# A change to a kernel

A Trainium2 kernel in raw Bass. Each change is traced through the code before it is run; then its result is given, and at the end why.

## The inputs

From the reference program:

~~~python
D_MODEL = 1024
BATCH = 1
SEQ = 256
DEPTH = 2
N_MIXERS = 2
N_META = 16
RMS_EPS = 1e-6
RET_HEADS = 4
RET_QK_DIM = D_MODEL // RET_HEADS
RET_V_DIM = 2 * D_MODEL // RET_HEADS
RET_CHUNK = 128
ROPE_BASE = 10000.0
LRU_WIDTH = D_MODEL
LRU_BLOCKS = 4
LRU_BLOCK_W = LRU_WIDTH // LRU_BLOCKS
LRU_C = 8.0
LRU_CONV_W = 4
LRU_CONV_LEFT = 2
FFN_HIDDEN = 3 * D_MODEL
FFN_CONV_W = 3
FFN_CONV_LEFT = 1
N_RET = (DEPTH + 1) // 2
N_LRU = DEPTH // 2
kernel_name = "hybrid_retention_rglru_convffn_encoder"
_drawn_inputs = setup_inputs
def setup_inputs(seed: int = 0) -> dict:
    key = jax.random.key(seed)
    ks = jax.random.split(key, 20)
    D, R, F, NB, bw = D_MODEL, LRU_WIDTH, FFN_HIDDEN, LRU_BLOCKS, LRU_BLOCK_W
    nrm = jax.random.normal
    a0 = jax.random.uniform(ks[12], (N_LRU, 2, R), jnp.float32, 0.9, 0.999)
    p = a0 ** (1.0 / LRU_C)
    lam = jnp.log(p) - jnp.log1p(-p)
    return {
        "x": nrm(ks[0], (BATCH, SEQ, D), jnp.float32),
        "meta_tokens": nrm(ks[1], (N_META, D), jnp.float32),
        "norm_gains": 1.0 + 0.05 * nrm(ks[2], (DEPTH, 4, D), jnp.float32),
        "ret_w_in": nrm(ks[3], (N_RET, D, 6 * D), jnp.float32) * D ** -0.5,
        "ret_w_out": nrm(ks[4], (N_RET, 2 * D, D), jnp.float32) * (2 * D) ** -0.5,
        "lru_w_in": nrm(ks[5], (N_LRU, D, 2 * R), jnp.float32) * D ** -0.5,
        "lru_conv_w": nrm(ks[6], (N_LRU, LRU_CONV_W, R), jnp.float32) * LRU_CONV_W ** -0.5,
        "lru_conv_b": 0.01 * nrm(ks[7], (N_LRU, R), jnp.float32),
        "lru_w_a": nrm(ks[8], (N_LRU, 2, NB, bw, bw), jnp.float32) * bw ** -0.5,
        "lru_b_a": 0.01 * nrm(ks[9], (N_LRU, 2, R), jnp.float32),
        "lru_w_i": nrm(ks[10], (N_LRU, 2, NB, bw, bw), jnp.float32) * bw ** -0.5,
        "lru_b_i": 0.01 * nrm(ks[11], (N_LRU, 2, R), jnp.float32),
        "lru_lambda": lam,
        "lru_w_out": nrm(ks[13], (N_LRU, R, D), jnp.float32) * R ** -0.5,
        "ffn_w_in": nrm(ks[14], (DEPTH, D, 2 * F), jnp.float32) * D ** -0.5,
        "ffn_conv_w": nrm(ks[15], (DEPTH, FFN_CONV_W, 2 * F), jnp.float32) * FFN_CONV_W ** -0.5,
        "ffn_conv_b": 0.01 * nrm(ks[16], (DEPTH, 2 * F), jnp.float32),
        "ffn_w_out": nrm(ks[17], (DEPTH, F, D), jnp.float32) * F ** -0.5,
    }
def setup_inputs(seed=0):
    import zlib
    import numpy as np
    out = dict(_drawn_inputs(seed))
    spreads = {}
    factors = {'lru_b_a': 45.412, 'lru_b_i': 27.139, 'ffn_conv_b': 3.056}
    for name, (base, spread) in spreads.items():
        noise = np.random.default_rng([zlib.crc32(name.encode()), seed]).standard_normal(out[name].shape)
        drawn = base * np.exp(spread * noise) if base else spread * noise
        out[name] = __import__('jax').numpy.asarray(drawn.astype(out[name].dtype))
    for name, factor in factors.items():
        out[name] = (out[name] * factor).astype(out[name].dtype)
    return out
~~~

## The kernel

This version passes the check below. Parts that the changes do not touch are left out, as marked.

~~~python
from contextlib import ExitStack
import concourse.bass as bass
from concourse import mybir
import numpy as np
F32 = mybir.dt.float32
F16 = mybir.dt.float16
ALU = mybir.AluOpType
ACTF = mybir.ActivationFunctionType
AX_X = mybir.AxisListType.X
P = 128
BANK = 512
EPS = 1e-6
W_SCALE = 2.0 ** 6
A_SCALE = 2.0 ** 4
UNSCALE = 1.0 / (W_SCALE * A_SCALE)
D = 1024
SEQ = 256
META = 16
T = SEQ + META
DT = D // P
HEADS = 4
FFN = 3 * D
FT = FFN // P
# ... lines 24 to 29 left out
HEAD_V = 2 * D // HEADS
DECAY_W = 2 * P + T
BLOCK = 32
TURNED = (0, 1, 3)
TOK_BLOCKS = -(-T // BLOCK)
PART_BLOCKS = -(-(T - 96) // BLOCK)
KC = 8
CW = 512
# ... lines 38 to 62 left out
SPLIT = T - 96
NORM_BASE = (0, DT, 3 * DT, 5 * DT)
PARTS = (slice(0, SPLIT), slice(SPLIT, T))
# ... lines 66 to 71 left out
ESTIMATE = {which: n + 1 for n, which in enumerate(_order)}
# ... lines 73 to 84 left out
def build(nc, tokens, gains, lru_pars, ffn_pars, chunks, ident, rope, decay, out):
    ctx = ExitStack()
    with ctx:
# ... lines 88 to 101 left out
        y_hi = sb("y_hi", [P, FT, T], F16)
        y_lo = sb("y_lo", [P, FT, T], F16)
        ident_sb = sb("ident_sb", [P, 2 * P])
        ones_sb = sb("ones_sb", [P, P])
# ... lines 106 to 112 left out
        rs0 = sb("rs0", [P, T])
        rs1 = sb("rs1", [P, T])
        roots = sb("roots", [P, T + TOK_BLOCKS * BLOCK])
        rs = roots[:, T:]
        rs_in = roots[:, 0:T]
        sq_sum = sb("sq_sum", [P, T])
        tok_part = rs1[:, BLOCK:BLOCK + TOK_BLOCKS]
# ... lines 120 to 146 left out
        osq = sq[:, 0:4, :]
# ... lines 148 to 199 left out
        ps = ctx.enter_context(nc.psum_tensor("ps", [P, 8, BANK], F32))
        X, Y = 0, 4
        GATE_SET = [X, Y, X, Y, Y, X, Y, X]
        STAT = X
        STAT_IN = [Y + 3, Y + 3, Y + 3, X + 3]
        STAT_AT = BANK - BLOCK
        HEAD_BANKS = [(X, Y), (Y, X), (X, Y), (Y, X)]
        FULL = [X, Y]
        PART_BANK = [(Y, X), (X, Y)]
# ... lines 209 to 284 left out
        sum_o = sem("sum_o")
        o_turned = sem("o_turned")
        part_turned = sem("part_turned")
        gn_up = sem("gn_up")
# ... lines 289 to 342 left out
        def _(sp):
# ... lines 344 to 373 left out
            for c in range(1, FFN0_IN):
# ... lines 375 to 377 left out
                if c == 1:
                    sp.dma_start(rope_sb[:], rope).then_inc(table_landed, 16)
                    sp.dma_start(ident_sb[:], ident).then_inc(ident_landed, 16)
# ... lines 381 to 410 left out
        def _(act):
            def prep(c, q, i=0):
                act.wait_ge(w_landed[c % 2][q // 2], landed(c) + 32 * i)
                if c in (GW0, GW1):
                    act.wait_ge(fylo_made, FFN_CHUNKS)
                elif c == GT0:
                    act.wait_ge(w_used, used(ffn_out(0, 2 * FFN_OUT_K - 2)))
                elif c == XR1:
                    act.wait_ge(w_used, used(FFN0_IN))
                elif c == FFN1_IN + 1:
                    act.wait_ge(w_used, used(LRU_OUT + 1))
                elif c == LRU_OUT + 1:
                    act.wait_ge(w_used, used(XR1))
                elif c >= 2 and c not in elsewhere:
                    act.wait_ge(w_used, freed(c, q) + 2 * SUB * i)
                act.activation(part(0, c, q), flat(stage, c, q), ACTF.Copy, scale=W_SCALE).then_inc(whi_made, 1)
            def estimate(bank, t0, up, n_up, n, times=1.0):
                act.wait_ge(up, n_up)
                if n > 1:
                    act.wait_ge(rs_made, n - 1)
                act.activation(rs0[:, t0:T], ps[:, bank, t0:T], ACTF.Abs_reciprocal_sqrt, scale=times,
                               bias=eps_sb[:, 0:1]).then_inc(rs_est, 1)
            def estimate_blocks(bank, up, n_up, n, size, at=0, blocks=TOK_BLOCKS):
                act.wait_ge(up, n_up)
                if n > 1:
                    act.wait_ge(rs_made, n - 1)
                act.activation(rs0[:, 0:blocks], ps[:, bank, at:at + blocks], ACTF.Abs_reciprocal_sqrt,
                               scale=1.0 / size, bias=eps_sb[:, 0:1]).then_inc(rs_est, 1)
# ... lines 439 to 443 left out
            def norm_input(i, t0):
                for first, count in ((0, 1), (1, 1), (2, 1), (3, 1), (4, 2), (6, 2)):
                    act.wait_ge(h_new, (i - 1) * DT + first + count)
# ... lines 447 to 483 left out
            def out_square(c, i, half, n, t0, q=SUB - 1):
# ... lines 485 to 488 left out
                bank = FULL[i] if i < 2 else (X, Y)[half]
# ... lines 490 to 512 left out
            def join_first(c):
# ... lines 514 to 517 left out
                estimate_blocks(PART_BANK[0][0], ms_up, MEAN[("post", 0, 0)], ESTIMATE[("post", 0, 0)], D, BANK // 2,
                                PART_BLOCKS)
# ... lines 520 to 578 left out
            def head_y(h):
                act.wait_ge(y_raw, h + 1)
                act.activation(y_hi[:, 4 * h:4 * h + 4, :], oT, ACTF.Copy).then_inc(yhi_made, 1)
            def head_squares(h):
                bank = HEAD_BANKS[h][0]
                act.wait_ge(o_up, h + 1)
                for n in range(4):
                    last = act.activation(osq[:, n, :], ps[:, bank + n, 0:T], ACTF.Square, scale=1.0 / A_SCALE ** 2)
                last.then_inc(o_sq, 1)
            for h in range(HEADS):
# ... lines 589 to 621 left out
                if h:
                    v_copy()
                    prep(c + 4, 0)
                    estimate_blocks(HEAD_BANKS[h][0] + 3, gn_up, h, ESTIMATE[("head", h - 1)], HEAD_V)
# ... lines 626 to 634 left out
                act.wait_ge(g_out, h + 1)
                act.activation(gT, gT, ACTF.Silu, scale=-0.5 * UNSCALE).then_inc(g_silu, 1)
                if h:
                    head_y(h - 1)
                    prep(c + 4, 1)
                if h == HEADS - 1:
                    head_squares(h)
                if h:
# ... lines 643 to 649 stand in the diff
            out_squares(c + 1, 0, 0, 0)
            for n in (3, 4):
                for q in range(SUB):
                    prep(c + n, q)
            join_first(c + 3)
            prep(FFN0_IN + 2, 0)
            prep(FFN0_IN + 2, 1)
            estimate_input(1, 0)
            def ffn_chunk(layer, first_in, j):
# ... lines 659 to 664 left out
                for n in range(4):
                    last = act.activation(u_cv[b][:, n, t0:T], u_in[b][:, n, t0:T], ACTF.Identity,
                                          scale=tap_col(layer, j, 1, n), bias=tap_col(layer, j, 3, n))
                last.then_inc(mid_tap, 1)
                for n in range(4):
                    last = act.activation(u_left[:, n, t0:T - 1], u_in[b][:, n, t0:T - 1], ACTF.Copy,
                                          scale=tap_col(layer, j, 0, n))
                last.then_inc(left_made, 1)
# ... lines 673 to 682 left out
                act.activation(y_hi[:, 2 * j:2 * j + 2, t0:T], u_y[b][:, :, t0:T], ACTF.Copy).then_inc(yhi_made, 1)
# ... lines 684 to 716 left out
            def gates(n):
                blk, d, s = n // 2, n % 2, GATE_SET[n]
                act.wait_ge(gates_up, n + 1)
                for to, base, first in ((lr, LBA, s), (li, LBI, s + 2)):
                    for m in range(2):
                        last = act.activation(to[blk][:, d, m, :], ps[:, first + m, 0:T], ACTF.Tanh,
                                              scale=UNSCALE / 2, bias=lpar(base, d * DT + 2 * blk + m))
                last.then_inc(r_out, 1)
            def pairs_of(blk):
                return [(d, m, d * DT + 2 * blk + m) for d in range(2) for m in range(2)]
            def block_exps(blk):
                act.wait_ge(r_out, 2 * blk + 2)
                for d, m, j in pairs_of(blk):
                    last = act.activation(la[blk][:, d, m, :], lr[blk][:, d, m, :], ACTF.Exp,
                                          scale=spc[:, 1, j:j + 1], bias=spc[:, 1, j:j + 1])
                last.then_inc(exps, 1)
            def block_tanhs(blk):
                act.wait_ge(exps, blk + 1)
                for d, m, j in pairs_of(blk):
                    last = act.activation(lr[blk][:, d, m, :], lr[blk][:, d, m, :], ACTF.Tanh,
                                          scale=spc[:, 0, j:j + 1], bias=spc[:, 0, j:j + 1])
                last.then_inc(rates, 1)
# ... lines 739 to 749 left out
            def lru_y_last():
                act.wait_ge(ly_first, 1)
                act.activation(y_hi[:, 6, T0_LRU_OUT:T], xc[:, 6, T0_LRU_OUT:T], ACTF.Copy).then_inc(yhi_first, 1)
                act.wait_ge(ly_raw, 4)
                act.activation(y_hi[:, 7, T0_LRU_OUT:T], xc[:, 7, T0_LRU_OUT:T], ACTF.Copy).then_inc(yhi_made, 1)
            def lru_y(blk):
                act.wait_ge(ly_raw, blk + 1)
                act.activation(y_hi[:, 2 * blk:2 * blk + 2, T0_LRU_OUT:T],
# ... lines 758 to 859 left out
        def _(dve):
            step = [0]
            def mark(ins):
                step[0] += 1
                ins.then_inc(dve_step, 1)
                return step[0]
            def after(n):
                dve.wait_ge(dve_step, n)
            def link(ins):
                after(mark(ins))
            def prep(c, q, i=0):
                dve.wait_ge(whi_made, SUB * c + q + 1 + 2 * SUB * i)
                if c in (GW0, GW1):
                    dve.wait_ge(fylo_made, FFN_CHUNKS)
                elif c >= 2 and c not in elsewhere:
                    dve.wait_ge(w_used, freed(c, q) + 2 * SUB * i)
                dve.scalar_tensor_tensor(out=part(1, c, q), in0=flat(stage, c, q), scalar=W_SCALE, in1=part(0, c, q),
                                         op0=ALU.mult, op1=ALU.subtract).then_inc(wlo_made, 1)
            def rsqrt(to, bank, t0, n, times=1.0):
                dve.wait_ge(rs_est, n)
                if times == 1.0:
                    link(dve.tensor_tensor(rs1[:, t0:T], rs0[:, t0:T], rs0[:, t0:T], ALU.mult))
                else:
                    link(dve.scalar_tensor_tensor(out=rs1[:, t0:T], in0=rs0[:, t0:T], scalar=times, in1=rs0[:, t0:T],
                                                  op0=ALU.mult, op1=ALU.mult))
                link(dve.scalar_tensor_tensor(out=rs1[:, t0:T], in0=ps[:, bank, t0:T], scalar=EPS / times,
                                              in1=rs1[:, t0:T], op0=ALU.add, op1=ALU.mult))
                dve.scalar_tensor_tensor(out=to[:, t0:T], in0=rs1[:, t0:T], scalar=3.0, in1=rs0[:, t0:T],
                                         op0=ALU.subtract, op1=ALU.mult).then_inc(rs_made, 1)
                dve.wait_ge(rs_made, n)
            def token_blocks(v):
                flat = v.rearrange("p a t -> p (a t)")
                turned = flat[:, 2 * T:2 * T + TOK_BLOCKS * BLOCK]
                link(dve.transpose(turned, flat[:, 0:TOK_BLOCKS * BLOCK]))
                return dve.tensor_reduce(out=tok_part, in_=turned.rearrange("p (b j) -> p b j", j=BLOCK),
                                         op=ALU.add, axis=AX_X)
            def rsqrt_blocks(to, bank, n, size, at=0, blocks=TOK_BLOCKS):
                est, root = rs0[:, 0:blocks], rs1[:, 0:blocks]
                dve.wait_ge(rs_est, n)
                link(dve.scalar_tensor_tensor(out=root, in0=est, scalar=1.0 / size, in1=est, op0=ALU.mult, op1=ALU.mult))
                link(dve.scalar_tensor_tensor(out=root, in0=ps[:, bank, at:at + blocks], scalar=EPS * size, in1=root,
                                              op0=ALU.add, op1=ALU.mult))
                link(dve.scalar_tensor_tensor(out=root, in0=root, scalar=3.0, in1=est, op0=ALU.subtract, op1=ALU.mult))
                dve.transpose(to.rearrange("p (b j) -> p b j", j=BLOCK),
                              root.unsqueeze(2).to_broadcast([P, blocks, BLOCK])).then_inc(rs_made, 1)
                dve.wait_ge(rs_made, n)
# ... lines 906 to 915 left out
            def out_scale(i, t0):
                for dt in range(4):
                    dve.wait_ge(m_sq, i * DT + dt + 1)
                    last = dve.tensor_scalar(mT[:, dt, t0:T], ps[:, FULL[i] + dt, t0:T], gain(2 * i + 1, dt), None,
                                             ALU.mult)
                last.then_inc(m_scaled, 1)
            def rsqrt_part(i, part):
                cols = PARTS[part]
                dve.wait_ge(rs_est, ESTIMATE[("post", i, part)])
                link(dve.tensor_tensor(rs1[:, cols], rs0[:, cols], rs0[:, cols], ALU.mult))
                link(dve.scalar_tensor_tensor(out=rs1[:, cols], in0=part_mean(i, part, cols), scalar=EPS,
                                              in1=rs1[:, cols], op0=ALU.add, op1=ALU.mult))
                dve.scalar_tensor_tensor(out=rs[:, cols], in0=rs1[:, cols], scalar=3.0, in1=rs0[:, cols],
                                         op0=ALU.subtract, op1=ALU.mult).then_inc(rs_made, 1)
                dve.wait_ge(rs_made, ESTIMATE[("post", i, part)])
            def part_low(i, part, pair):
                dve.wait_ge(ahi_made, (i + 1) * DT + DT * (i + part) + 2 * pair + 2)
                for dt in (2 * pair, 2 * pair + 1):
                    last = dve.scalar_tensor_tensor(out=a_lo[:, dt, PARTS[part]], in0=hT[:, dt, PARTS[part]],
                                                    scalar=gain(2 * i + 2, dt), in1=a_hi[:, dt, PARTS[part]],
                                                    op0=ALU.mult, op1=ALU.subtract)
                last.then_inc(alo_made, 2)
            def residual_part(i, part):
                cols = PARTS[part]
                dve.wait_ge(m_scaled, i + 1)
                for pair in range(4):
# ... lines 942 to 944 left out
                    link(dve.tensor_tensor(mT[:, two, cols], mT[:, two, cols],
                                           rs[:, cols].unsqueeze(1).to_broadcast([P, 2, cols.stop - cols.start]),
# ... lines 947 to 953 left out
            def part_blocks():
# ... lines 955 to 957 left out
                link(dve.tensor_tensor(rs0[:, cols], sq[:, 4, cols], sq[:, DT - 1, cols], ALU.add))
                turned = rs1[:, 2 * BLOCK:(2 + PART_BLOCKS) * BLOCK]
                link(dve.transpose(turned, rs0[:, 0:PART_BLOCKS * BLOCK]))
                dve.tensor_reduce(out=tok_part[:, 0:PART_BLOCKS], in_=turned.rearrange("p (b j) -> p b j", j=BLOCK),
# ... lines 962 to 973 left out
            def residual_parts(i):
                if i:
                    rsqrt_part(i, 0)
                else:
                    rsqrt_blocks(rs[:, 0:PART_BLOCKS * BLOCK], PART_BANK[0][0], ESTIMATE[("post", 0, 0)], D, BANK // 2,
                                 PART_BLOCKS)
# ... lines 980 to 987 left out
                mark(dve.tensor_tensor(two, two, sq[:, 2:4, :], ALU.add))
# ... lines 989 to 992 left out
                if i + 1 in TURNED:
                    link(dve.tensor_tensor(sq[:, 0, :], sq[:, 0, :], sq[:, 1, :], ALU.add))
                    token_blocks(sq).then_inc(sum_h, 1)
                else:
                    dve.tensor_tensor(sq_sum[:], sq[:, 0, :], sq[:, 1, :], ALU.add).then_inc(sum_h, 1)
            def residual(i, t0):
                rsqrt(rs, STAT, t0, ESTIMATE[("post", i)])
                def scaled(n, count):
                    tiles = slice(JOIN_ORDER[n], JOIN_ORDER[n] + count)
                    dve.wait_ge(m_scaled, i + JOIN_ORDER[n] + count)
                    return dve.tensor_tensor(mT[:, tiles, t0:T], mT[:, tiles, t0:T],
                                             rs[:, t0:T].unsqueeze(1).to_broadcast([P, count, T - t0]), ALU.mult)
# ... lines 1005 to 1015 left out
                step_four = mark(scaled(4, 2))
                low(3)
                after(step_four)
                added(4, 2)
                step_six = mark(scaled(6, 2))
                low(4)
                after(step_six)
# ... lines 1023 to 1031 left out
                dve.wait_ge(h_sq, (i + 1) * DT + 4)
                mark(dve.tensor_tensor(two, two, four, ALU.add))
                if i == 2:
                    prep(FFN1_IN + 1, 1)
                    prep(FFN1_IN + 1, 2)
                dve.wait_ge(h_sq, (i + 2) * DT)
                link(dve.tensor_tensor(six, six, sq[:, 6:8, t0:T], ALU.add))
                link(dve.tensor_tensor(two, two, six, ALU.add))
# ... lines 1040 to 1045 stand in the diff
            dve.wait_ge(ahi_made, 1)
            dve.tensor_scalar(norms[:, :, 0, :], norms[:, :, 0, :], A_SCALE, None, ALU.mult).then_inc(gain_ready, 1)
            dve.tensor_scalar(norms[:, :, 1, :], norms[:, :, 1, :], -UNSCALE / 2, None, ALU.mult)
            dve.wait_ge(gain_ready, 1)
            for dt in range(DT):
                norm_low(0, dt, dt, 0)
                if dt < KC - 2:
                    if dt % 2:
# ... lines 1054 to 1070 left out
            token_blocks(sq).then_inc(sum_h, 1)
# ... lines 1072 to 1074 left out
            def times_rs(dst, first, t0=0):
                return dve.tensor_tensor(dst[:, :, t0:T], ps[:, first:first + 4, t0:T],
                                         rs_in[:, t0:T].unsqueeze(1).to_broadcast([P, 4, T - t0]), ALU.mult)
            def v_evict(h):
                bank = HEAD_BANKS[h][0] if h else Y
                dve.wait_ge(w_used, used(RET_IN[h]))
                dve.transpose(v_blocks, ps[:, bank:bank + 4, 0:2 * P])
                dve.transpose(v_edge, ps[:, bank:bank + 4, T - 32:T]).then_inc(v_out, 1)
            def head_gated(h):
                bank = HEAD_BANKS[h][0]
# ... lines 1085 to 1088 left out
                dve.scalar_tensor_tensor(out=oT, in0=ps[:, bank:bank + 4, 0:T], scalar=-0.5 / A_SCALE, in1=gT,
                                         op0=ALU.mult, op1=ALU.mult).then_inc(o_gated, 1)
            def head_y(h):
                dve.wait_ge(o_gated, h + 1)
                dve.tensor_tensor(oT, oT, rs[:, 0:T].unsqueeze(1).to_broadcast([P, 4, T]),
                                  ALU.mult).then_inc(y_raw, 1)
            def head_low(h):
                dve.wait_ge(yhi_made, h + 1)
                dve.tensor_tensor(y_lo[:, 4 * h:4 * h + 4, :], oT, y_hi[:, 4 * h:4 * h + 4, :],
                                  ALU.subtract).then_inc(ylo_made, 1)
            def parameters():
                dve.wait_ge(par_landed, 32)
                taps = cpar.rearrange("p l c (t g n) -> p (l c) t g n", t=4, g=2)
                for g in range(2):
                    scale = A_SCALE if g == 0 else 1.0
                    last = dve.tensor_scalar(taps[:, :, 0:3, g, :], taps[:, :, 0:3, g, :], scale * -UNSCALE / 2, None,
                                             ALU.mult)
                last = dve.tensor_scalar(taps[:, :, 3, 0, :], taps[:, :, 3, 0, :], A_SCALE, None, ALU.mult)
                last.then_inc(par_raw, 1)
# ... lines 1108 to 1135 left out
            for h in range(HEADS):
                c = RET_IN[h]
                A, G = HEAD_BANKS[h]
# ... lines 1139 to 1143 left out
                if h == 0:
                    dve.wait_ge(rst_up, 1)
                    for n, (_, m) in enumerate(TOK_TILES):
                        last = dve.tensor_scalar(rs_tok[0:m, n:n + 1], ps[0:m, Y + 3, n * P:n * P + 1],
                                                 -0.5 * UNSCALE * A_SCALE, None, ALU.mult)
                    link(last)
# ... lines 1150 to 1162 left out
                for x, op in ((0, ALU.subtract), (1, ALU.add)):
                    mark(dve.tensor_tensor(rot[:, x], qk[:, x], cos, ALU.mult))
# ... lines 1165 to 1171 left out
                if h:
                    dve.wait_ge(sum_o, h)
                    token_blocks(osq).then_inc(o_turned, 1)
# ... lines 1175 to 1177 left out
                def v_halves():
                    for n, (_, m) in enumerate(TOK_TILES):
                        dve.wait_ge(vs_out, NTT * h + n + 1)
                        dve.tensor_scalar(vsum[0:m, n, 1:2], vsum[0:m, n, 0:1], -1.0 / HEAD_V, None,
                                          ALU.mult).then_inc(vmean, 1)
                    for n, (_, m) in enumerate(TOK_TILES):
# ... lines 1184 to 1187 left out
                        last = dve.scalar_tensor_tensor(out=to, in0=vs[n][0:m], scalar=vsum[0:m, n, 1:2],
                                                        in1=v_hi4[0:m, n], op0=ALU.add, op1=ALU.subtract)
                    last.then_inc(vlo_made, 1)
# ... lines 1191 to 1198 left out
                for n, m, first_key in ((0, P, 0), (1, P, P), (2, EDGE, T - EDGE)):
                    last = dve.tensor_tensor(sT[0:m, n, :], ps[0:m, A + n, 0:T],
                                             decay_sb[0:m, h, 2 * P - first_key:2 * P - first_key + T], ALU.mult)
                last.then_inc(s_dec, 1)
                dve.tensor_tensor(s_hi[R_KEY:P, 2, :], ps[EDGE:2 * EDGE, A + 2, 0:T],
                                  decay_sb[EDGE:2 * EDGE, h, 2 * P - T + 2 * EDGE:2 * P + 2 * EDGE], ALU.mult)
                if h:
                    rsqrt_blocks(rs, A + 3, ESTIMATE[("head", h - 1)], HEAD_V)
# ... lines 1207 to 1216 left out
                if h + 1 < HEADS:
# ... lines 1218 to 1220 left out
                        v_evict(h + 1)
                if h:
                    head_low(h - 1)
                if h + 1 < HEADS:
                    prep(c + 4, 3)
                    if h:
                        v_evict(h + 1)
                else:
# ... lines 1229 to 1241 stand in the diff
            parameters()
            out_scale(0, 0)
            for n in (3, 4):
                for q in range(SUB):
                    prep(c + n, q)
            for n in (1, 2, 3):
                part_add(0, n)
            part_blocks()
# ... lines 1250 to 1255 left out
            def ffn_chunk(layer, first_in, j):
# ... lines 1257 to 1266 left out
                for n in range(4):
                    last = dve.scalar_tensor_tensor(
                        out=u_cv[b][:, n, t0:T - 1], in0=u_in[b][:, n, t0 + 1:T], scalar=tap_col(layer, j, 2, n),
                        in1=u_cv[b][:, n, t0:T - 1], op0=ALU.mult, op1=ALU.add)
                last.then_inc(right_tap, 1)
# ... lines 1272 to 1281 left out
                dve.tensor_tensor(y_lo[:, 2 * j:2 * j + 2, t0:T], u_y[b][:, :, t0:T], y_hi[:, 2 * j:2 * j + 2, t0:T],
# ... lines 1283 to 1305 left out
            def x_evict(k):
                dve.wait_ge(w_used, used((XR0, XR1)[k]))
                times_rs(x_raw[k], (X, Y)[k]).then_inc(x_out, 1)
            def x_tap(k, pair, tap):
                shift = tap - LRU_LEFT
                a, b = max(0, -shift), T - max(0, shift)
                for n in (2 * pair, 2 * pair + 1):
                    j = 4 * k + n
                    dve.wait_ge(x_mid, j + 1)
                    last = dve.scalar_tensor_tensor(
                        out=xc[:, j, a:b], in0=x_raw[k][:, n, a + shift:b + shift], scalar=lpar(LC, tap * DT + j),
                        in1=xc[:, j, a:b], op0=ALU.mult, op1=ALU.add)
                return last
            def x_taps(k, pair, taps):
                for tap in taps:
                    if tap == LRU_TAPS - 1:
                        x_tap(k, pair, tap).then_inc(x_conv, 1)
                    else:
                        tapped = mark(x_tap(k, pair, tap))
                        after(tapped)
# ... lines 1326 to 1329 left out
            def gated_x(blk):
                x_both = xc[:, 2 * blk:2 * blk + 2, :].unsqueeze(1).to_broadcast([P, 2, 2, T])
                dve.wait_ge(r_out, 2 * blk + 2)
                return mark(dve.scalar_tensor_tensor(out=li[blk], in0=li[blk], scalar=1.0, in1=x_both, op0=ALU.add,
# ... lines 1334 to 1338 left out
            def lru_v(blk, gated):
                dve.wait_ge(q_made, blk + 1)
                after(gated)
                dve.scalar_tensor_tensor(out=li[blk], in0=la[blk], scalar=2.0, in1=li[blk], op0=ALU.subtract,
                                         op1=ALU.mult).then_inc(v_made, 1)
            def lru_a(blk):
                dve.wait_ge(v_made, blk + 1)
                return mark(dve.tensor_scalar(la[blk], la[blk], -1.0, 1.0, ALU.mult, ALU.add))
            def lru_drive(blk):
                dve.wait_ge(root, blk + 1)
                dve.wait_ge(v_made, blk + 1)
                return mark(dve.tensor_tensor(li[blk], li[blk], lr[blk], ALU.mult))
            def lru_scan(blk, driven, a=None):
                after(driven)
                if a is None:
                    dve.wait_ge(a_made, blk - 1)
                else:
                    after(a)
                decay_of = a_late.get(blk, la[blk])
                for d, h, t0 in ((0, hf, 0), (1, hb, T0_LRU_OUT)):
                    for m in range(2):
                        way = slice(None, None, 1 - 2 * d)
                        last = dve.tensor_tensor_scan(h[:, 2 * blk + m, t0:T][:, way], decay_of[:, d, m, t0:T][:, way],
                                                      li[blk][:, d, m, t0:T][:, way], 0.0, ALU.mult, ALU.add)
                last.then_inc(scanned, 1)
# ... lines 1364 to 1367 left out
            def gate_evict(k):
                if k == 0:
                    dve.wait_ge(w_used, used(GT0))
                    times_rs(ggel[0], X, T0_LRU_OUT).then_inc(gt_out, 1)
                else:
                    for two in (0, 2):
                        dve.wait_ge(w_used, used(GT1, two + 1))
                        last = dve.tensor_tensor(ggel[1][:, two:two + 2, T0_LRU_OUT:T], ps[:, Y + two:Y + two + 2, T0_LRU_OUT:T],
                                                 rs_in[:, T0_LRU_OUT:T].unsqueeze(1).to_broadcast([P, 2, T - T0_LRU_OUT]),
                                                 ALU.mult)
                    last.then_inc(gt_out, 1)
# ... lines 1379 to 1392 left out
            def lru_y_low(blk):
                two = slice(2 * blk, 2 * blk + 2)
                dve.wait_ge(yhi_made, Y_LRU + blk + 1)
                dve.tensor_tensor(y_lo[:, two, T0_LRU_OUT:T], xc[:, two, T0_LRU_OUT:T],
                                  y_hi[:, two, T0_LRU_OUT:T], ALU.subtract).then_inc(ylo_made, 1)
# ... lines 1398 to 1506 left out
        def _(pool):
            step = [0]
            def link(ins):
                step[0] += 1
                ins.then_inc(pool_step, 1)
                pool.wait_ge(pool_step, step[0])
            def sum_parts(i):
                pool.wait_ge(m_sq, i * DT + 2)
                ins = pool.tensor_tensor(sq_sum[:], sq[:, 0, :], sq[:, 1, :], ALU.add)
                for dt in (2, 3):
                    link(ins)
                    pool.wait_ge(m_sq, i * DT + dt + 1)
                    ins = pool.tensor_tensor(sq_sum[:], sq_sum[:], sq[:, dt, :], ALU.add)
# ... lines 1520 to 1522 left out
                for n in range((4, 3)[i]):
# ... lines 1524 to 1526 left out
                    ins = pool.tensor_tensor(sq_sum[:, cols], sq_sum[:, cols], sq[:, 4 + n, cols], ALU.add)
                ins.then_inc(sum_m, 1)
            pool.memset(last_keys[:, :, 2:4, :], 0.0).then_inc(last_set, 1)
            pool.memset(ones_sb[:], 1.0 / D).then_inc(ones_set, 1)
            for h in range(HEADS - 1):
                pool.wait_ge(o_sq, h + 1)
                link(pool.tensor_tensor(osq[:, 0:2, :], osq[:, 0:2, :], osq[:, 2:4, :], ALU.add))
                pool.tensor_tensor(osq[:, 0, :], osq[:, 0, :], osq[:, 1, :], ALU.add).then_inc(sum_o, 1)
# ... lines 1535 to 1539 left out
        def _(pe):
# ... lines 1541 to 1544 left out
            def chunk(c, banks, xh, xl, k0, t0, first=True, last=True, need=None, i=0, stat=None, stat_k=KC - 1,
                      bank3=None, ks=range(KC)):
                wh, wl = weights(c)
                for k in ks:
                    if k % 2 == 0 or k == ks[0]:
                        pe.wait_ge(wlo_made, SUB * c + k // 2 + 1 + 2 * SUB * i)
                    if need:
                        need(k0 + k)
                    if stat and k == stat_k:
                        stat()
                    for n in range(4):
                        if bank3 and k == 0 and n == 3:
                            bank3()
                        col = slice(n * P, (n + 1) * P)
                        mm = three(ps[:, banks + n, t0:T], wh[:, k, col], wl[:, k, col],
                                   xh[:, k0 + k, t0:T], xl[:, k0 + k, t0:T],
                                   first and k == 0, last and k == KC - 1)
                    if k % 2 == 1:
                        mm.then_inc(w_used, 1)
# ... lines 1564 to 1621 left out
            def chunk_normed(c, i, t0):
                wh, wl = weights(c)
                for first in range(0, KC, 2):
                    two = [(at, JOIN_ORDER[at]) for at in (first, first + 1)]
                    late = first >= KC - 4
                    if late:
                        pe.wait_ge(whi_made, SUB * c + first // 2 + 1)
                    else:
                        pe.wait_ge(wlo_made, SUB * c + max(JOIN_ORDER[first] // 2, 1) + 1)
                    for at, k in two:
# ... lines 1632 to 1634 left out
                        for n in range(4):
                            col = slice(n * P, (n + 1) * P)
                            pe.matmul(ps[:, X + n, t0:T], wh[:, k, col], a_hi[:, k, t0:T], start=at == 0, stop=False)
                            if not late:
                                pe.matmul(ps[:, X + n, t0:T], wl[:, k, col], a_hi[:, k, t0:T], start=False, stop=False)
                    for at, k in two:
                        if at == KC - 1:
                            for k_low in JOIN_ORDER[KC - 4:]:
                                if k_low == KC - 2:
                                    pe.wait_ge(m_scaled, i - 1 + DT)
                                    pe.wait_ge(whi_made, SUB * (c + 1) + 1)
                                    for k_next in range(2):
                                        high_products(c + 1, Y, t0, k_next)
                                if k_low % 2 == 0:
                                    pe.wait_ge(wlo_made, SUB * c + k_low // 2 + 1)
                                for n in range(4):
                                    mm = pe.matmul(ps[:, X + n, t0:T], wl[:, k_low, n * P:(n + 1) * P],
                                                   a_hi[:, k_low, t0:T], start=False, stop=False)
                        pe.wait_ge(alo_made, NORM_BASE[i] + at + 1)
                        for n in range(4):
                            mm = pe.matmul(ps[:, X + n, t0:T], wh[:, k, n * P:(n + 1) * P], a_lo[:, k, t0:T],
                                           start=False, stop=at == KC - 1)
                    if first in (2, KC - 2):
                        mm.then_inc(w_used, 2)
            def normed_parts(c, i, k_mean):
                wh, wl = weights(c)
                bank = PART_BANK[i - 1][0]
                for part, cols in enumerate(PARTS):
                    for pair in range(KC // 2):
# ... lines 1664 to 1667 left out
                        for k in (2 * pair, 2 * pair + 1):
                            pe.wait_ge(ahi_made, NORM_BASE[i] + DT * part + k + 1)
                            for n in range(4):
                                col = slice(n * P, (n + 1) * P)
                                pe.matmul(ps[:, bank + n, cols], wh[:, k, col], a_hi[:, k, cols], start=k == 0,
                                          stop=False)
                                pe.matmul(ps[:, bank + n, cols], wl[:, k, col], a_hi[:, k, cols], start=False,
                                          stop=False)
                        pe.wait_ge(alo_made, NORM_BASE[i] + DT * part + 2 * pair + 2)
                        for k in (2 * pair, 2 * pair + 1):
                            for n in range(4):
                                mm = pe.matmul(ps[:, bank + n, cols], wh[:, k, n * P:(n + 1) * P], a_lo[:, k, cols],
# ... lines 1680 to 1682 left out
            def part_sum(i, part):
                if (i, part) == (0, 0):
                    pe.wait_ge(ones_set, 1)
                    pe.wait_ge(part_turned, 1)
                    pe.matmul(part_mean(0, 0, PARTS[0])[:, 0:PART_BLOCKS], ident_sb[:, P:2 * P],
                              tok_part[:, 0:PART_BLOCKS], start=True, stop=True).then_inc(ms_up, 1)
                    return
                o = part_mean(i, part, PARTS[part])
                if part:
                    pe.wait_ge(sum_m, 2 * i + 2)
                    mm = pe.matmul(o, ones_sb[:], sq_sum[:, PARTS[1]], start=True, stop=i == 0)
                    if i:
                        pe.wait_ge(m_sq_b, 4 * i + 4)
                        mm = pe.matmul(o, ones_sb[:], sq[:, DT - 1, PARTS[1]], start=False, stop=True)
                    mm.then_inc(ms_up, 1)
                else:
                    pe.wait_ge(part_added, 3 * i + 3)
                    pe.matmul(o, ones_sb[:], sq[:, 4, PARTS[0]], start=True, stop=False)
                    pe.wait_ge(m_sq, i * DT + DT)
                    pe.matmul(o, ones_sb[:], sq[:, DT - 1, PARTS[0]], start=False, stop=True).then_inc(ms_up, 1)
            def part_product(i, part, n, c, k, k0, first, last):
                wh, wl = weights(c)
                col, cols = slice(n * P, (n + 1) * P), PARTS[part]
                return three(part_out(i, part, n), wh[:, k, col], wl[:, k, col], y_hi[:, k0 + k, cols],
                             y_lo[:, k0 + k, cols], first, last)
            def part_chunk(c, i, part, k0, first, ks=range(KC)):
                if part and first and ks[0] == 0:
                    pe.wait_ge(m_scaled, i + 1)
                for k in ks:
                    if part == 0 and k % 2 == 0:
                        pe.wait_ge(wlo_made, SUB * c + k // 2 + 1)
                    for n in range(4):
                        mm = part_product(i, part, n, c, k, k0, first and k == 0, False)
                    if part and k % 2 == 1:
                        mm.then_inc(w_used, 1)
            def last_part(c, i, part, k0, ks=range(KC), ns=range(4), between=None):
                if part == 0:
                    pe.wait_ge(wlo_made, SUB * c + ks[-1] // 2 + 1)
                for n in ns:
                    for k in ks:
# ... lines 1723 to 1725 left out
                    if ks[-1] == KC - 1:
                        mm.then_inc(w_used if part else part_up, 1)
            def mean_input(i, t0):
                def issue():
# ... lines 1730 to 1732 left out
                    if i in TURNED:
                        o, ones, sums = ps[:, STAT_IN[i], STAT_AT:STAT_AT + TOK_BLOCKS], ident_sb[:, P:2 * P], tok_part
                    else:
                        o, ones, sums = ps[:, STAT_IN[i], t0:T], ones_sb[:], sq_sum[:, t0:T]
                    pe.matmul(o, ones, sums, start=True, stop=True).then_inc(ms_up, 1)
                return issue
            def stat_in_read(i):
                return lambda: pe.wait_ge(rs_made, ESTIMATE[("pre", i)])
            def mean_part(i, t0, dt, start=False):
# ... lines 1742 to 1747 left out
                mm = pe.matmul(ps[:, STAT, t0:T], ones_sb[:],
                               sq_sum[:, t0:T] if dt is None else sq[:, dt, t0:T], start=start, stop=dt == DT - 1)
                if dt == DT - 1:
                    mm.then_inc(ms_up, 1)
            def keep_clock(k):
                for _ in range(24):
                    pe.matmul(ps[:, STAT + 1, 0:T], y_hi[:, k, 0:P], y_hi[:, k + 1, :], start=True, stop=True)
            one_high, one_row = [nc.const_aps.tensor(1.0, [P, n], mybir.dt.bfloat16) for n in (P, T)]
            for _ in range(18):
# ... lines 1757 to 1769 stand in the diff
                pe.wait_ge(v_out, 1)
                pe.wait_ge(ident_landed, 16)
                for n, (m0, m) in enumerate(TOK_TILES):
                    mm = pe.transpose(ps[0:m, Y + 3, n * P:(n + 1) * P], rs_in[:, m0:m0 + m], ident_sb[:, 0:P])
                mm.then_inc(rst_up, 1)
            chunk_first()
            for h in range(HEADS):
                c = RET_IN[h]
                A, G = HEAD_BANKS[h]
                if h:
                    pe.wait_ge(v_out, h + 1)
                    chunk(c + 1, A, a_hi, a_lo, 0, 0)
                    pe.wait_ge(o_sq, h)
                    pe.wait_ge(o_gated, h)
                    chunk(c + 2, G, a_hi, a_lo, 0, 0)
                else:
                    chunk_bank3_last(c + 1, A, a_hi, a_lo, 0, mean_input(0, 0), 4, between=turned_root)
                    chunk(c + 2, G, a_hi, a_lo, 0, 0, bank3=lambda: pe.wait_ge(rst_made, 1))
                pe.wait_ge(rot_done, 2 * h + 2)
                if h:
                    head_norm(h - 1, A + 3)
# ... lines 1791 to 1804 left out
                if h + 1 < HEADS:
                    chunk(RET_IN[h + 1], G, a_hi, a_lo, 0, 0)
                else:
                    chunk(RET_OUT, X, y_hi, y_lo, 0, 0, last=False, need=heads, ks=range(4))
                pe.wait_ge(vlo_made, h + 1)
                pe.wait_ge(slo_made, h + 1)
                for e in range(4):
                    if h and e == 3:
                        pe.wait_ge(rs_made, ESTIMATE[("head", h - 1)])
                    col = slice(e * P, (e + 1) * P)
                    for n in range(2):
                        three(ps[:, A + e, 0:T], v_hi[:, n, col], v_lo[:, n, col], s_hi[:, n, :], s_lo[:, n, :],
                              n == 0, False)
                    if e == 0:
                        pe.wait_ge(v_again, h + 1)
                    mm = pe.matmul(ps[:, A + e, 0:T], v_hi[:, 2, col], s_hi[:, 2, :],
# ... lines 1821 to 1829 stand in the diff
            part_chunk(c + 2, 0, 1, 0, True, range(4))
            part_sum(0, 0)
            part_chunk(c + 2, 0, 1, 0, True, range(4, KC))
            last_part(c + 3, 0, 1, KC)
            def ffn_in(layer, first_in, i_sub):
                t0 = ffn_first(layer)
                if layer == 0:
                    normed_parts(first_in, i_sub, 2)
# ... lines 1838 to 1841 left out
                with pe.Fori(0, FFN_CHUNKS // 2 - 1) as i:
                    for b in range(2):
                        pe.wait_ge(u_out, layer * FFN_CHUNKS + b + 1 + 2 * i)
                        chunk(first_in + 2 + b, FFN_BANKS[layer][b], a_hi, a_lo, 0, t0, i=i)
# ... lines 1846 to 1848 left out
            for n in range(2 * FFN_OUT_K - 1):
# ... lines 1850 to 1855 left out
                else:
                    chunk(ffn_out(0, n), FULL[1], y_hi, y_lo, kg * KC, 0, kg == 0, kg == FFN_OUT_K - 1, need=gated(0))
# ... lines 1858 to 1878 left out
            chunk_bank3_last(XR1, Y, a_hi, a_lo, 0, mean_input(2, 0), 2, stat_in_read(2))
            lru_gates(0, [(x_out, 1), (x_out, 2), (r_out, 1), (r_out, 2)])
            pe.wait_ge(r_out, 3)
            chunk(GT0, X, a_hi, a_lo, 0, T0_LRU_OUT)
# ... lines 1883 to 1886 left out
            for n in range(4):
                col = slice(n * P, (n + 1) * P)
                for k in range(KC):
                    mm = three(ps[:, Y + n, T0_LRU_OUT:T], wh[:, k, col], wl[:, k, col], a_hi[:, k, T0_LRU_OUT:T],
# ... lines 1891 to 1894 left out
            for blk in range(2):
                pe.wait_ge(yhi_made, Y_LRU + blk + 1)
                for half in range(2):
# ... lines 1898 to 1901 left out
                    if half == 0:
                        for m in range(4):
                            for kk in range(2):
                                k, o = 2 * blk + kk, ps[:, X + m, T0_LRU_OUT:T]
                                for w in (wh, wl):
                                    pe.matmul(o, w[:, 2 * q + kk, m * P:(m + 1) * P], y_hi[:, k, T0_LRU_OUT:T],
                                              start=k == 0 and w is wh, stop=False)
                        pe.wait_ge(ylo_made, HEADS + blk + 1)
                    for m in range(4):
                        col = slice(m * P, (m + 1) * P)
                        for kk in range(2):
                            k, o = 2 * blk + kk, ps[:, (X, Y)[half] + m, T0_LRU_OUT:T]
                            if half == 0:
                                mm = pe.matmul(o, wh[:, 2 * q + kk, col], y_lo[:, k, T0_LRU_OUT:T], start=False,
                                               stop=False)
                            else:
                                mm = three(o, wh[:, 2 * q + kk, col], wl[:, 2 * q + kk, col],
                                           y_hi[:, k, T0_LRU_OUT:T], y_lo[:, k, T0_LRU_OUT:T], k == 0, False)
                    mm.then_inc(w_used, 1)
            wh, wl = weights(LRU_OUT + 1)
            def late_product(w, y, blk, half, m, stop=False):
                for kk in range(2):
                    k, at = 2 * blk + kk, 4 * half + 2 * (blk - 2) + kk
                    mm = pe.matmul(ps[:, (X, Y)[half] + m, T0_LRU_OUT:T], w[:, at, m * P:(m + 1) * P],
# ... lines 1926 to 1932 left out
            late_products(wh, y_hi, 2, 0)
            late_products(wl, y_hi, 2, 0)
            pe.wait_ge(whi_made, SUB * (LRU_OUT + 1) + 3)
            late_products(wh, y_hi, 2, 1)
            pe.wait_ge(ylo_made, HEADS + 3)
            late_products(wh, y_lo, 2, 0)
            late_products(wh, y_lo, 2, 1)
            pe.wait_ge(yhi_first, 1)
            for kk in range(2):
                if kk:
                    pe.wait_ge(yhi_made, Y_LRU + 4)
                for m in range(4):
                    pe.matmul(ps[:, X + m, T0_LRU_OUT:T], wh[:, 2 + kk, m * P:(m + 1) * P], y_hi[:, 6 + kk, T0_LRU_OUT:T],
                              start=False, stop=False)
            pe.wait_ge(whi_made, SUB * (LRU_OUT + 1) + 4)
            late_products(wh, y_hi, 3, 1)
            pe.wait_ge(wlo_made, SUB * (LRU_OUT + 1) + 2)
            late_products(wl, y_hi, 3, 0)
            pe.wait_ge(ylo_made, HEADS + 4)
            for m in range(4):
                mm = late_product(wh, y_lo, 3, 0, m, True)
# ... lines 1954 to 2009 left out
def weight_chunks(inputs):
# ... lines 2011 to 2038 left out
    first = of[0].reshape(P, KC, CW)
# ... lines 2040 to 2075 left out
~~~

## The check

Each version is built for the chip and then run in the instruction-level simulator with its race detector on. The run must end, and the outputs must be finite and agree with the reference within bounds. A version can fail by a data race, a semaphore race, a deadlock, NaN or inf, wrong values, a read of memory that it has not written, or a refusal by the build. The simulator fills memory that was never written with NaN and refuses most reads of bytes that still belong to an earlier tile.

## Change 1, to the kernel above

~~~diff
--- before.py
+++ after.py
@@ -643,7 +643,7 @@
                     prep(c + 4, 2)
                 prep(c + 4, 3)
             c = RET_OUT
-            estimate(Y, 0, gn_up, HEADS, ESTIMATE[("head", HEADS - 1)], D / HEAD_V)
+            estimate_blocks(Y, gn_up, HEADS, ESTIMATE[("head", HEADS - 1)], HEAD_V)
             head_y(HEADS - 1)
             for q in range(SUB):
                 prep(c + 2, q)
@@ -1040,6 +1040,7 @@
                 link(dve.tensor_tensor(sq[:, 0, t0:T], sq[:, 0, t0:T], sq[:, 1, t0:T], ALU.add))
                 token_blocks(sq).then_inc(sum_h, 1)
             dve.memset(eps_sb[:], EPS).then_inc(eps_set, 1)
+            link(dve.memset(rs0[:, SPLIT:PART_BLOCKS * BLOCK], 0.0))
             dve.wait_ge(x_landed[0], 16)
             norms = gains_sb.rearrange("p (i w d) -> p i w d", w=2, d=DT)
             dve.tensor_scalar(a_hi[:, 0, :], hT[:, 0, :], gain(0, 0), A_SCALE, ALU.mult, ALU.mult).then_inc(ahi_made, 1)
@@ -1229,13 +1230,15 @@
                     prep(c + 4, 1)
                     dve.wait_ge(o_sq, HEADS)
                     link(dve.tensor_tensor(osq[:, 0:2, :], osq[:, 0:2, :], osq[:, 2:4, :], ALU.add))
-                    dve.tensor_tensor(osq[:, 0, :], osq[:, 0, :], osq[:, 1, :], ALU.add).then_inc(sum_o, 1)
+                    summed = mark(dve.tensor_tensor(osq[:, 0, :], osq[:, 0, :], osq[:, 1, :], ALU.add))
                     head_gated(h)
+                    after(summed)
+                    token_blocks(osq).then_inc(o_turned, 1)
                     prep(c + 4, 2)
-                    prep(c + 4, 3)
             c = RET_OUT
-            rsqrt(rs, Y, 0, ESTIMATE[("head", HEADS - 1)], D / HEAD_V)
+            rsqrt_blocks(rs, Y, ESTIMATE[("head", HEADS - 1)], HEAD_V)
             head_y(HEADS - 1)
+            prep(c + 1, 3)
             head_low(HEADS - 1)
             for q in range(SUB):
                 prep(c + 2, q)
@@ -1757,13 +1760,10 @@
                 pe.matmul(ps[:, X, 0:T], one_high, one_row, start=True, stop=True)
             def head_norm(h, bank):
                 if h == HEADS - 1:
-                    pe.wait_ge(sum_o, HEADS)
                     pe.wait_ge(o_gated, HEADS)
-                    o, ones, sums = ps[:, bank, 0:T], ones_sb[:], osq[:, 0, :]
-                else:
-                    pe.wait_ge(o_turned, h + 1)
-                    o, ones, sums = ps[:, bank, 0:TOK_BLOCKS], ident_sb[:, P:2 * P], tok_part
-                pe.matmul(o, ones, sums, start=True, stop=True).then_inc(gn_up, 1)
+                pe.wait_ge(o_turned, h + 1)
+                pe.matmul(ps[:, bank, 0:TOK_BLOCKS], ident_sb[:, P:2 * P], tok_part, start=True,
+                          stop=True).then_inc(gn_up, 1)
             def heads(k):
                 pe.wait_ge(ylo_made, k // 4 + 1)
             def turned_root():
@@ -1821,9 +1821,8 @@
                                    start=False, stop=True)
                 mm.then_inc(o_up, 1)
             c = RET_OUT
-            chunk(c, X, y_hi, y_lo, 0, 0, last=False, need=heads, stat=lambda: head_norm(HEADS - 1, Y), stat_k=7,
-                  ks=range(4, KC))
-            chunk(c + 1, X, y_hi, y_lo, KC, 0, first=False, need=heads)
+            chunk(c, X, y_hi, y_lo, 0, 0, last=False, need=heads, ks=range(4, KC))
+            chunk(c + 1, X, y_hi, y_lo, KC, 0, first=False, need=heads, stat=lambda: head_norm(HEADS - 1, Y), stat_k=0)
             part_chunk(c + 2, 0, 0, 0, True)
             for half in (range(KC // 2), range(KC // 2, KC)):
                 last_part(c + 3, 0, 0, KC, half)
~~~

### Trace

1. The diff by hunk.
 - ACT: the head 3 estimate becomes `estimate_blocks(Y, gn_up, HEADS, ..., HEAD_V)`, which touches `rs0[:, 0:9]` and `ps[:, Y, 0:9]`.
 - DVE start: a linked memset of `rs0[:, SPLIT:PART_BLOCKS * BLOCK]`, columns 176:192.
 - DVE head 3: the second add is marked and no longer raises `sum_o`. `token_blocks(osq)` is added and raises `o_turned`. `prep(c + 4, 3)` leaves and comes back as `prep(c + 1, 3)` after `head_y`. `rsqrt` becomes `rsqrt_blocks(rs, Y, ...)`.
 - PE `head_norm`: one form for every head, waiting on `o_turned` and writing 9 columns.
 - PE output projection: the statistic moves from k = 7 of chunk c to k = 0 of chunk c+1.

2. Sizes. T = 272, TOK_BLOCKS = 9, SPLIT = 176, PART_BLOCKS = ceil(176/32) = 6, so 6 × 32 = 192. `tok_part` is `rs1[:, 32:41]`. `roots` holds 272 + 288 columns, so `rs` is 288 wide, which is what a transpose of 9 blocks of 32 fills. `head_y` reads `rs[:, 0:T]`, all of it written.

3. Does the narrower estimate leave bytes unwritten? The old `estimate` wrote `rs0[:, 0:272]`; the new one writes 0:9. `part_blocks` writes `rs0[:, cols]`, 0:176, then transposes `rs0[:, 0:192]`, so 176:192 needs a writer. The new memset supplies zeros there, and `link` waits for it. It shares no column with an ACT `estimate_blocks` write to 0:9. Zeros sum to 0, and the bias EPS keeps the root finite. The printed line `link(dve.memset(rs0[:, SPLIT:...` closes it.

4. `token_blocks(osq)` on head 3. `osq` is four planes of 272, flat 1088. The transpose reads 0:288 and writes 544:832, which is planes 2 and 3. Are those planes still being read? The first add reads planes 2:4 and is linked, so it has completed. Plane 0's final sum is guarded by `after(summed)`. Columns 272:288 belong to plane 1, written by the linked add, hence finite. ACT's squares are finished, since DVE waits `o_sq` HEADS. The skill page on VectorE warns that its drain does not make a same-engine read after write safe; here each dependent pair has its own semaphore wait.

5. Is `tok_part` free at that moment? Its last reader is PE's `head_norm(2)`. That matmul raises `gn_up` to 3, ACT answers with `rs_est`, and DVE's `rsqrt_blocks` for head 2 waits for it earlier in iteration 3. The overwrite comes after. In the other direction, `part_blocks` rewrites `tok_part` only after DVE passes `rs_est` for head 3, which follows `gn_up` = 4. `root = rs1[:, 0:9]` does not touch columns 32:41. No overlap remains.

6. Semaphore counts. `o_turned` rises at h = 1, 2, 3 for heads 0, 1, 2, then once more in the h = 3 branch: four in total. `head_norm(3)` waits `h + 1` = 4, while heads 0 to 2 wait 1 to 3. All four increments are DVE's, in order. `sum_o` now ends at 3, from Pool; DVE waits on h = 1, 2, 3. The only printed wait for 4 was the removed one. The extra `dve_step` marks shift later numbers, which come from `step[0]` itself.

7. The removed `pe.wait_ge(sum_o, HEADS)`: does anything lose its guard? `o_turned` = 4 follows the transpose, which follows the sum. `o_gated` HEADS is still awaited, so DVE's read of banks Y to Y+3 is over before `start=True` on bank Y. ACT's squares read of the same banks precedes `o_sq` = 4, hence `o_turned` = 4. The Trainium skill's PSUM page says `first_mm` clears only the bank its output is in; chunk c+1 accumulates in X to X+3, so bank Y = 4 does not disturb its partial sums.

8. Does the later statistic deadlock? PE at chunk c+1, k = 0 waits `wlo_made` for quarter 0, `need(8)` → `ylo_made` ≥ 3, then `o_gated` 4 and `o_turned` 4. DVE has run `head_low(2)`, `prep(c + 4, 1)`, the sum, `head_gated` and `token_blocks` without needing chunk c+1. For head 3 the old `c + 4` is RET_OUT + 1: three chunks per head, and the following ACT and DVE loops prepare RET_OUT + 2 next. PE then issues the statistic, `gn_up` = 4.
 ACT, having done `prep(c + 4, 3)` before the estimate, produces `rs_est`; DVE runs the root, `head_y`, `prep(c + 1, 3)`, whose `whi_made` value is already reached, then `head_low(3)`, which waits `yhi_made` 4 from ACT's `head_y(3)`. PE meanwhile needs quarter 1 at k = 2, quarter 2 and `need(12)` → `ylo_made` 4 at k = 4, and quarter 3 at k = 6. None lies before the statistic that feeds it. No cycle.

9. Order of `wlo_made`: quarters 0, 1, 2, then 3 after `head_y`, then chunk c+2. The count still equals the quarter number, and each PE threshold keeps its meaning. The SP reload lines are left out; the moved prep waits only on work ACT does before its `prep(c + 2, q)` and on PE's `w_used` for a chunk before RET_OUT, so a stage slot's release cannot depend back on it through printed lines.

10. Can PE overwrite bank Y while the root still reads `ps[:, Y, 0:9]`? Chunk c+1 writes only X banks. `part_chunk(c + 2, 0, 0, ...)` comes after it on PE, and chunk c+1 at k = 4 waited `ylo_made` 4, raised by `head_low(3)`, which depends on `head_y(3)` and on `rs_made` for head 3. Both readers, ACT's estimate and DVE's second step, are complete. DVE reads only after `rs_est`, so the two engines do not meet in the bank.

11. Values. Old: mean = sum/1024 (`ones_sb` is 1/D), times = 1024/512 = 2, so (sum/1024 + EPS/2) · 2 · est² = (sum/512 + EPS) · est². New: est²/512 · (sum + 512·EPS), the same quantity, then −3 and × est as before. The matrix `ident_sb[:, P:2 * P]` with size HEAD_V is the one heads 0 to 2 use; its landing was awaited at head 0.

12. Is `sq` reused too early? `out_squares` on ACT follows the estimate, which waits `gn_up` 4, so DVE's reads and its writes to planes 2 and 3 have ended.

13. Weighing. The riskiest new access is `part_blocks` reading `rs0[:, 176:192]`, closed by the memset; next is the late statistic in bank Y, closed by `ylo_made` 4. Nothing printed fails, so a pass is forecast, with the remaining doubt in the SP lines left out.

Verdict before the run: it passes the check (chance of passing: 90 in 100).

### Result

The version passed the check. It also gave the right result on a Trainium2 chip.

## Why change 1 passed

A near version read memory that it had not written, or went out of bounds:

~~~text
RuntimeError: Attempt to read data for sbuf tensor rs0 (id: 27) accessed memory that's partially uninitialized
~~~

From that version to this one:

~~~diff
--- before.py
+++ after.py
@@ -1041,4 +1041,5 @@
                 token_blocks(sq).then_inc(sum_h, 1)
             dve.memset(eps_sb[:], EPS).then_inc(eps_set, 1)
+            link(dve.memset(rs0[:, SPLIT:PART_BLOCKS * BLOCK], 0.0))
             dve.wait_ge(x_landed[0], 16)
             norms = gains_sb.rearrange("p (i w d) -> p i w d", w=2, d=DT)
~~~

The easiest place to break was `rs0[:, 176:192]`. The old `estimate(Y, 0, gn_up, HEADS, ...)` wrote `rs0[:, 0:272]` before `part_blocks` ran. The new `estimate_blocks(Y, ...)` writes only 9 columns.

`part_blocks` fills `rs0[:, cols]`, likely the 176 columns of the first part (the line that sets `cols` is left out), and then reads 6 × 32 = 192 columns in `dve.transpose(turned, rs0[:, 0:PART_BLOCKS * BLOCK])`. The last 16 columns have no other writer ahead of that read in the printed lines. `link(dve.memset(rs0[:, SPLIT:PART_BLOCKS * BLOCK], 0.0))` supplies them and waits for its own completion.

The near version lacks exactly that line, and its message names `rs0` as "partially uninitialized". The message does not name the reading instruction; the transpose is the likely one. The rule comes from the check's statement that unwritten memory may as a rule not be read, and from the message.

The handshake also holds. `o_turned` reaches 4, which covers the removed wait on `sum_o`. Bank Y is not rewritten until `ylo_made` is 4, after both readers of the statistic.

The trace in hindsight. The forecast was right. Step 3 decided it: it saw that narrowing the estimate removed the writer of columns 176:192 and that the memset replaces it, which the near version's message confirms. Steps 6, 7, 8 and 10 close the semaphore and bank risks: `o_turned` counts 3 + 1 = 4, `need(8)` asks `ylo_made` 3, `need(12)` asks 4. Step 3 took `cols` as 0:176 although its definition is left out. Step 8's chunk numbering, step 11's content of `ident_sb[:, P:2 * P]` and step 9's SP reloads also rest on left-out lines. The passing run and the right chip result settle the SP doubt for this version.

To carry over. When a change narrows a write to a scratch buffer, check every later read of that buffer that is padded up to whole blocks, since the old wide write may have been the only writer of the padding.
